# A change to a kernel

A Trainium2 kernel in raw Bass. Each change is traced through the code before it is run; then its result is given, and at the end why.

## The inputs

From the reference program:

~~~python
D_MODEL = 1024
BATCH = 1
SEQ = 256
DEPTH = 2
CTX_LEN = 256
GRID_W = 64
N_DIR = 2
N_BRANCH = 3
BRANCH_WIDTH = 512
RMS_EPS = 1e-6
NEG_INF = -1e30
RWKV_HEAD = 64
RWKV_HEADS = BRANCH_WIDTH // RWKV_HEAD
RWKV_DECAY_LORA = 64
RWKV_A_LORA = 64
RWKV_V_LORA = 32
RWKV_G_LORA = 128
RWKV_LNX_EPS = 64e-5
NA_HEAD = 64
NA_HEADS = BRANCH_WIDTH // NA_HEAD
NA_WIN_R = 8
NA_WIN_C = 16
NA_QC = 16
NA_BAND = NA_QC + NA_WIN_C
NA_NCB = GRID_W // NA_QC
MLSTM_HEADS = 4
MLSTM_DQK = 64
MLSTM_DV = BRANCH_WIDTH // MLSTM_HEADS
MLSTM_CHUNK = 64
GATE_CAP = 15.0
ROPE_ROT = MLSTM_DQK // 4
ROPE_BASE = 10000.0
N_EXPERTS = 64
TOP_K = 8
N_GROUPS = 8
TOPK_GROUPS = 4
D_EXPERT = 128
D_SHARED = 256
ROUTED_SCALE = 2.5
RWKV_COLS = 3 * BRANCH_WIDTH + N_DIR * RWKV_DECAY_LORA + N_DIR * RWKV_A_LORA + RWKV_G_LORA
NA_COLS = 3 * BRANCH_WIDTH
MLSTM_QK = MLSTM_HEADS * MLSTM_DQK
MLSTM_COLS = 2 * MLSTM_QK + 2 * BRANCH_WIDTH + 2 * N_DIR * MLSTM_HEADS
GATE_COLS = N_BRANCH * D_MODEL
~~~

The reference program's inputs, by name, type and shape:

~~~text
x: float32 [1, 256, 1024]
c: float32 [1, 1024]
ctx: float32 [1, 256, 1024]
c_ctx: float32 [1024]
w_ada: float32 [2, 1024, 6144]
b_ada: float32 [2, 6144]
norm1_g: float32 [2, 1024]
norm2_g: float32 [2, 1024]
w_in: float32 [2, 1024, 8080]
rw_mu: float32 [2, 1920]
rw_w0: float32 [2, 2, 512]
rw_w2: float32 [2, 2, 64, 512]
rw_a0: float32 [2, 2, 512]
rw_a2: float32 [2, 2, 64, 512]
rw_k_k: float32 [2, 512]
rw_k_a: float32 [2, 512]
rw_r_k: float32 [2, 8, 64]
rw_g2: float32 [2, 128, 512]
rw_lnx_g: float32 [2, 512]
rw_lnx_b: float32 [2, 512]
rw_v0: float32 [1, 512]
rw_v1: float32 [1, 512, 32]
rw_v2: float32 [1, 32, 512]
na_qn_g: float32 [2, 64]
na_kn_g: float32 [2, 64]
na_rpb: float32 [2, 8, 15, 31]
ml_i_bias: float32 [2, 2, 4]
ml_f_bias: float32 [2, 2, 4]
ml_norm_g: float32 [2, 512]
w_branch: float32 [2, 3, 512, 1024]
w_out: float32 [2, 1024, 1024]
moe_router: float32 [2, 1024, 64]
moe_bias: float32 [2, 64]
moe_w_gate: float32 [2, 64, 1024, 128]
moe_w_up: float32 [2, 64, 1024, 128]
moe_w_down: float32 [2, 64, 128, 1024]
sh_w_gate: float32 [2, 1024, 256]
sh_w_up: float32 [2, 1024, 256]
sh_w_down: float32 [2, 256, 1024]
~~~

## The kernel

This version passes the check below. Parts that the changes do not touch are left out, as marked.

~~~python
from contextlib import ExitStack
import numpy as np
import concourse.bass as bass
from concourse import mybir
F32 = mybir.dt.float32
U32 = mybir.dt.uint32
ALU = mybir.AluOpType
ACT = mybir.ActivationFunctionType
AX = mybir.AxisListType
P = 128
D = 1024
KD = D // P
SEQ = 256
CTX = 256
T = CTX + SEQ
DEPTH = 2
C = 512
KC = C // P
# ... lines 19 to 23 left out
ML_HEADS = 4
# ... lines 25 to 45 left out
R_T, K_T, V_T, WD_T, AD_T, GD_T, GATE_T = 0, 4, 8, 12, 13, 14, 15
NQ_T, NK_T, MQ_T, MK_T, MO_T = 0, 4, 8, 10, 12
PAR = {}
def _par_layout():
    at = 0
# ... lines 51 to 59 left out
    at = 0
# ... lines 61 to 69 left out
def constants():
    c = np.zeros((P, NCST), np.float32)
    def put(name, a):
        at, n = CST[name]
# ... lines 74 to 111 left out
    key, query = np.arange(P)[:, None], np.arange(P)[None, :]
# ... lines 113 to 117 left out
class Signal:
    def __init__(self, sem, base=0):
        self.sem = sem
        self.base = base
    def at(self, n):
        return self.base + n
    def advance(self, n):
        self.base += n
class Kit:
    def __init__(self, nc):
        self.nc, self.free, self.used, self.count = nc, [], [], 0
    def signals(self, *names, fresh=False):
        out = []
        for n in names:
            self.count += 1
            if fresh or not self.free:
                s = Signal(self.nc.alloc_semaphore(f"{n}_{self.count}"))
            else:
                s = self.free.pop(0)
            if not fresh:
                self.used.append(s)
            out.append(s)
        return out
# ... lines 141 to 143 left out
    def cst(self, name, rows=P):
        at, n = CST[name]
        return self.cst_sb[0:rows, at:at + n]
    def par(self, l, name, rows=P):
        at, n = PAR[name]
        return self.par_sb[0:rows, l * NPAR + at:l * NPAR + at + n]
# ... lines 150 to 154 left out
    at, g = {2: (1, "n1"), 3: (1, "n1"), 8: (4, "n2"), 9: (4, "n2")}[b]
# ... lines 156 to 182 left out
def stage_start(nc, k, x, h, pr):
# ... lines 184 to 189 left out
    with ExitStack() as ctx:
# ... lines 191 to 194 left out
        sg = ctx.enter_context(nc.sbuf_tensor("cv_sig", [P, KD, 2], F32))
# ... lines 196 to 201 left out
        with nc.Block(no_gpsimd_drain=True) as block:
            @block.sync
            def _(sp):
                sp.dma_start(cv[:], k.d_c).then_inc(cst_in.sem, 16)
                sp.dma_start(k.cst_sb[:], k.d_cst).then_inc(cst_in.sem, 16)
                sp.dma_start(k.par_sb[:], k.d_par).then_inc(cst_in.sem, 16)
                for i in range(2):
                    sp.dma_start(x[:, 4 * i:4 * i + 4], k.d_xin[:, 4 * i:4 * i + 4]).then_inc(x_in[i].sem, 16)
                for j in range(ADA_FIRST):
                    sp.dma_start(blocks[j], k.d_ada[0, j].rearrange("p (k n) -> p k n", k=KD)).then_inc(ada_in[j].sem, 16)
                load_projection(sp, k, 0, 0)
                load_projection(sp, k, 0, 1)
            @block.scalar
            def _(act):
                act.wait_ge(cst_in.sem, cst_in.at(48))
                act.activation(sg[:], cv[:], ACT.Sigmoid).then_inc(silu.sem, 1)
                for c in range(KD):
                    act.wait_ge(x_in[c // 4].sem, x_in[c // 4].at(16))
                    act.activation(tmp[:, c], x[:, c], ACT.Square).then_inc(sq_done.sem, 1)
                act.wait_ge(sum_done.sem, sum_done.at(1))
                act.activation(rstd[:], psS[:], ACT.Sqrt, scale=1.0 / D, bias=k.cst("eps")[:, 0:1]).then_inc(root_done.sem, 1)
                for j in range(ADA_FIRST):
                    act.wait_ge(block_done.sem, block_done.at(j + 1))
                    if j >= 2:
                        act.wait_ge(turned.sem, turned.at(j - 1))
                    act.activation(row[:, j % 2], ps[:, j % 2, 0:P], ACT.Copy).then_inc(row_out.sem, 1)
                act.wait_ge(scaled.sem, scaled.at(KD))
                act.wait_ge(ready.sem, ready.at(1))
                for c in range(KD):
                    act.activation(h[:, c, 0:CTX], tmp[:, c, 0:CTX], ACT.Identity, scale=k.mod[:, 0, 0, KD + c:KD + c + 1],
                                   bias=k.mod[:, 0, 0, c:c + 1])
            @block.tensor
            def _(pe):
                pe.wait_ge(cst_in.sem, cst_in.at(48))
                for c in range(KD):
                    pe.wait_ge(sq_done.sem, sq_done.at(c + 1))
# ... lines 238 to 255 left out
            def _(dve):
                dve.memset(ps[:], 0.0).then_inc(zeroed.sem, 1)
                dve.wait_ge(silu.sem, silu.at(1))
                dve.tensor_tensor(k.silu[:], sg[:], cv[:], ALU.mult).then_inc(silu.sem, 1)
                dve.wait_ge(root_done.sem, root_done.at(1))
                dve.reciprocal(rstd[:], rstd[:])
                dve.drain()
                for c in range(KD):
                    dve.tensor_tensor(tmp[:, c], x[:, c], rstd[:], ALU.mult).then_inc(scaled.sem, 1)
# ... lines 265 to 272 left out
                dve.memset(k.scratch[:, 0:1], 0.0).then_inc(ready.sem, 1)
# ... lines 274 to 282 left out
def stage_norm(nc, k, l, which, x, h, t0, x_home=None):
    sq_done, sum_done, root_done, scaled, h_done, x_saved = k.signals(
        "norm_sq", "norm_sum", "norm_root", "norm_scaled", "norm_h", "norm_x_saved")
    N = T - t0
    shift, scale = (0, 1) if which == 1 else (3, 4)
    with ExitStack() as ctx:
# ... lines 289 to 291 left out
        with nc.Block(no_gpsimd_drain=True) as block:
            if x_home is not None:
                @block.sync
                def _(sp):
                    load_projection(sp, k, l, 0)
                    load_projection(sp, k, l, 1)
                    sp.dma_start(x_home, x[:]).then_inc(x_saved.sem, 16)
                    sp.wait_ge(x_saved.sem, x_saved.at(16))
            @block.scalar
            def _(act):
                for c in range(KD):
                    act.activation(tmp[:, c, t0:T], x[:, c, t0:T], ACT.Square).then_inc(sq_done.sem, 1)
                act.wait_ge(sum_done.sem, sum_done.at(1))
                act.activation(rstd[:, t0:T], ps[:, 0:N], ACT.Sqrt, scale=1.0 / D, bias=k.cst("eps")[:, 0:1]
                               ).then_inc(root_done.sem, 1)
                for c in range(KD):
                    act.wait_ge(scaled.sem, scaled.at(c + 1))
                    for s in range(2):
                        if s * CTX >= t0:
                            last = act.activation(h[:, c, s * CTX:(s + 1) * CTX], tmp[:, c, s * CTX:(s + 1) * CTX],
                                                  ACT.Identity,
                                                  scale=k.mod[:, l, s, scale * KD + c:scale * KD + c + 1],
                                                  bias=k.mod[:, l, s, shift * KD + c:shift * KD + c + 1])
                    last.then_inc(h_done.sem, 1)
            @block.vector
            def _(dve):
                dve.wait_ge(root_done.sem, root_done.at(1))
                dve.reciprocal(rstd[:, t0:T], rstd[:, t0:T])
                dve.drain()
                for c in range(KD):
                    dve.tensor_tensor(tmp[:, c, t0:T], x[:, c, t0:T], rstd[:, t0:T], ALU.mult).then_inc(scaled.sem, 1)
            @block.tensor
            def _(pe):
                for c in range(KD):
                    pe.wait_ge(sq_done.sem, sq_done.at(c + 1))
                    last = pe.matmul(ps[:, 0:N], k.cst("ones"), tmp[:, c, t0:T], start=c == 0, stop=c == KD - 1)
                last.then_inc(sum_done.sem, 1)
# ... lines 329 to 332 left out
def stage_projection(nc, k, l, h, pr, pn, vna, vml):
# ... lines 334 to 336 left out
    late = {R_T + c for c in range(KC)} | {GD_T} | {16 + t for t in (*range(NQ_T, NQ_T + 4), MQ_T, MQ_T + 1, *range(MO_T, MO_T + 4))}
# ... lines 338 to 343 left out
    with ExitStack() as ctx:
# ... lines 345 to 352 left out
        with nc.Block(no_gpsimd_drain=True) as block:
            @block.sync
            def _(sp):
                def load_ada(a):
                    if a < NA:
                        if a >= 3:
                            sp.wait_ge(ada_summed.sem, ada_summed.at(a - 2))
                        sp.dma_start(aring[:, a % 3], k.d_ada[ada[a][0], ada[a][1]].rearrange("p (k n) -> p k n", k=KD)
                                     ).then_inc(ada_in[a % 3].sem, 16)
                sp.dma_start(k.d_h, h[:]).then_inc(h_saved.sem, 16)
                load_ada(0)
                load_ada(1)
                for j in range(2, NBLK):
                    load_ada(2 * j - 2)
                    sp.wait_ge(tile_done.sem, tile_done.at(4 * (j - 1)))
                    load_projection(sp, k, l, j)
                    load_ada(2 * j - 1)
                for a in range(2 * NBLK - 2, NA):
                    load_ada(a)
                sp.wait_ge(h_saved.sem, h_saved.at(16))
# ... lines 373 to 415 left out
            def _(act):
                def row_out(a):
                    act.wait_ge(ada_done.sem, ada_done.at(a + 1))
                    if a >= 2:
                        act.wait_ge(ada_turned.sem, ada_turned.at(a - 1))
                    act.activation(row[:, a % 2], psA[:, 0:P], ACT.Copy).then_inc(ada_out.sem, 1)
                for n in range(4 * NBLK):
                    act.wait_ge(tile_done.sem, tile_done.at(n + 1))
                    if n < 36:
                        dst = (pr if n < 16 else pn if n < 32 else vna)[:, n % (16 if n < 32 else 4), first(n):T]
                        act.activation(dst, ps[:, n % NB, first(n):T], ACT.Copy).then_inc(tile_out.sem, 1)
                    else:
                        act.activation(vml[:, n % 4, :, 0:P], ps[:, n % NB].rearrange("p (h v) -> p h v", h=ML_HEADS),
                                       ACT.Copy).then_inc(tile_out.sem, 1)
                    if NA and n % 2 and n > 1:
                        row_out(n // 2 - 1)
                if NA:
                    row_out(NA - 1)
            @block.vector
            def _(dve):
# ... lines 436 to 458 left out
                def finish(a):
# ... lines 460 to 466 left out
                    dve.memset(k.scratch[:, 0:1], 0.0).then_inc(ada_mod.sem, 1)
# ... lines 468 to 478 left out
def stage_attention(nc, k, l, pn, vna):
    qt0 = 0 if l == 0 else 2
    NP = HEADS // 2
# ... lines 482 to 490 left out
    with ExitStack() as ctx:
        def sb(name, shape):
            return ctx.enter_context(nc.sbuf_tensor(f"na_{name}{l}", shape, F32))
# ... lines 494 to 496 left out
        rk = sb("rk", [P, NP, T])
# ... lines 498 to 510 left out
        with nc.Block(no_gpsimd_drain=True) as block:
            @block.sync
            def _(sp):
                sp.dma_start(bias[:], k.d_nab[l].rearrange("p (h q n) -> p h q n", h=HEADS, q=2)
                             ).then_inc(bias_in.sem, 16)
            @block.scalar
            def _(act):
                for i in range(NP):
                    act.activation(ksq[:, i], pn[:, NK_T + i], ACT.Square).then_inc(sq_done.sem, 1)
                for i in range(NP):
                    act.wait_ge(ksum_ps.sem, ksum_ps.at(i + 1))
                    act.activation(rk[:, i], psS[:, i], ACT.Ln, scale=1.0 / HD, bias=k.cst("eps")[:, 0:1]
                                   ).then_inc(logged.sem, 1)
                act.wait_ge(qsum_ps.sem, qsum_ps.at(1))
                act.activation(rq[:, qt0:4], psQ[:, qt0:4], ACT.Ln, scale=1.0 / HD, bias=k.cst("eps")[:, 0:1]
                               ).then_inc(logged.sem, 1)
                for i in range(NP):
                    act.wait_ge(logged.sem, logged.at(i + 1))
                    act.activation(rk[:, i], rk[:, i], ACT.Exp, scale=-0.5).then_inc(rk_done.sem, 1)
                act.wait_ge(logged.sem, logged.at(NP + 1))
# ... lines 531 to 558 left out
            def _(dve):
# ... lines 560 to 566 left out
                for i in range(NP):
                    dve.wait_ge(rk_done.sem, rk_done.at(i + 1))
                    dve.scalar_tensor_tensor(out=pn[:, NK_T + i], in0=pn[:, NK_T + i], scalar=gain[:, 1:2],
                                             in1=rk[:, i], op0=ALU.mult, op1=ALU.mult).then_inc(normed.sem, 1)
# ... lines 571 to 588 left out
                def scaled(v):
# ... lines 590 to 603 left out
            def _(pe):
                for i in range(NP):
                    pe.wait_ge(sq_done.sem, sq_done.at(i + 1))
                    pe.matmul(psS[:, i], k.cst("blk"), ksq[:, i], start=True, stop=True).then_inc(ksum_ps.sem, 1)
# ... lines 608 to 658 left out
        for sg, n in zip((bias_in, sq_done, qsq_done, ksum_ps, qsum_ps, logged, rk_done, rq_done, normed, s_ps, s_out,
                          max_done, exp_done, t_done, pt_out, o_ps, o_scaled, o_turned, o_out),
                         (16, NP, NP, NP, 1, NP + 1, NP, 1, NP, NU, NU, NU, NU, 2 * NU, 2 * NU, 2 * NU, NU, NU, NU)):
            sg.advance(n)
def stage_mlstm(nc, k, l, pr, pn, vml, h1):
# ... lines 664 to 674 left out
    with ExitStack() as ctx:
        def sb(name, shape):
            return ctx.enter_context(nc.sbuf_tensor(f"ml_{name}{l}", shape, F32))
        def pp(name, shape):
            return ctx.enter_context(nc.psum_tensor(f"ml_{name}{l}", shape, F32))
# ... lines 680 to 696 left out
        sq = sb("sq", [P, ML_HEADS, 4, P])
# ... lines 698 to 702 left out
        psB = pp("psB", [P, 512])
# ... lines 704 to 724 left out
        with nc.Block(no_gpsimd_drain=True) as block:
            @block.sync
            def _(sp):
                for u in range(AHEAD_SLOTS):
                    load_gate(sp, k, l, u)
                sp.dma_start(mc[:], k.d_mlc).then_inc(cst_in.sem, 16)
                for u in range(AHEAD_SLOTS, AHEAD[l]):
                    load_gate(sp, k, l, u)
                sp.wait_ge(k.ahead_out.sem, k.ahead_out.at(HEAD + MID))
                sp.dma_start(k.d_gates[:, 0:HEAD + MID, c0:T], k.gates[:, 0:HEAD + MID]).then_inc(saved.sem, 16)
                sp.wait_ge(saved.sem, saved.at(16))
                sp.wait_ge(k.ahead_out.sem, k.ahead_out.at(NF))
                sp.dma_start(k.d_gates[:, HEAD + MID:NF, c0:T], k.gates[:, HEAD + MID:NF]).then_inc(saved.sem, 16)
                sp.wait_ge(saved.sem, saved.at(32))
            @block.gpsimd
            def _(pool):
                for d in range(2):
                    pool.memset(w[:, d], 0.0)
                pool.memset(vml[:, :, :, P:MV], 1.0).then_inc(zeroed.sem, 1)
            @block.scalar
            def _(act):
# ... lines 746 to 769 left out
                for u, (h, d) in enumerate(units):
# ... lines 771 to 783 left out
                    act.activation(bs[:, d, c0:T], psB[:, c0:T], ACT.Copy).then_inc(bs_done.sem, 1)
# ... lines 785 to 808 left out
            def _(dve):
# ... lines 810 to 833 left out
                dve.tensor_scalar(gc[:], g[:, 0:CTX], F[:, CTX - 1:CTX], None, ALU.add).then_inc(b_done.sem, 1)
# ... lines 835 to 895 left out
            def _(pe):
                for i in range(4):
                    if i >= 2:
                        pe.wait_ge(rot_done.sem, rot_done.at(i - 1))
                    pe.matmul(psT[:, i % 2, 0:SEQ], k.cst("perm"), pn[:, MQ_T + i, CTX:T],
# ... lines 901 to 915 left out
                def spread(u):
# ... lines 917 to 919 left out
                    pe.matmul(psB[:, c0:T], sel[:, d * 4 + h], b[:, c0:T], start=True, stop=True).then_inc(bb_done.sem, 1)
                def scores(h):
# ... lines 922 to 928 left out
                    for i in range(2):
                        last = pe.matmul(psA[:, 2, i * SEQ:(i + 1) * SEQ],
                                         pn[r:r + HD, kt, CTX + i * P:CTX + (i + 1) * P], pn[r:r + HD, qt, CTX:T],
# ... lines 932 to 963 left out
        for sg, n in zip((cap_in, tanh_done, sig_done, log_done, b_done, gt_ps, gt_done, rot_ps, rot_done, cst_in, zeroed,
# ... lines 965 to 967 left out
            sg.advance(n)
        for j, signal in enumerate(k.ahead_in):
            signal.advance(16 * len(range(j, AHEAD[l], AHEAD_SLOTS)))
        k.ahead_done.advance(AHEAD[l])
        k.ahead_out.advance(AHEAD[l])
def stage_rwkv_features(nc, k, l, pr, sg, aa, kk, ka, g):
    (w_in, mix_done, sum_done, own_done, shifted, act_done, lora_done, lora_out, vf_moved, kk_raw,
     ksq_done, ksum_done, kclamped, klogged, kroot_done, kk_done, ka_done) = k.signals(
        "rw_w_in", "rw_mix", "rw_shift_sum", "rw_shift_own", "rw_shifted", "rw_lora_in", "rw_lora", "rw_lora_out",
        "rw_vf", "rw_kk_raw", "rw_ksq", "rw_ksum", "rw_kclamped", "rw_klog", "rw_kroot", "rw_kk", "rw_ka")
    late = l == DEPTH - 1
    NS = 3
    order = [WD_T, AD_T, GD_T, *range(K_T, K_T + KC), *range(V_T, V_T + KC), *range(R_T, R_T + KC)]
# ... lines 981 to 983 left out
    def first(t):
        return CTX if late and (t == GD_T or R_T <= t < R_T + KC) else 0
# ... lines 986 to 990 left out
    with ExitStack() as ctx:
        def sb(name, shape):
            return ctx.enter_context(nc.sbuf_tensor(f"rf_{name}{l}", shape, F32))
# ... lines 994 to 998 left out
        sq = sb("sq", [P, KC, T])
# ... lines 1000 to 1008 left out
        with nc.Block(no_gpsimd_drain=True) as block:
            @block.sync
            def _(sp):
                sp.dma_start(lw[:], k.d_lora[l]).then_inc(w_in.sem, 16)
                if l:
                    sp.dma_start(vf[:], k.d_vf).then_inc(vf_moved.sem, 16)
                else:
                    sp.wait_ge(shifted.sem, shifted.at(VS + KC))
                    sp.dma_start(k.d_vf, pr[:, V_T:V_T + KC]).then_inc(vf_moved.sem, 16)
                    sp.wait_ge(vf_moved.sem, vf_moved.at(16))
            @block.scalar
            def _(act):
# ... lines 1021 to 1025 left out
                def job(n):
                    kind, d, c = jobs[n]
                    act.wait_ge(lora_done.sem, lora_done.at(n + 1))
                    if kind == "w":
                        last = act.activation(sg[:, d, c], ps[:, n % 4], ACT.Sigmoid,
                                              bias=k.par(l, "w0")[:, d * KC + c:d * KC + c + 1])
                    elif kind == "a":
                        last = act.activation(aa[:, d, c], ps[:, n % 4], ACT.Sigmoid,
                                              bias=k.par(l, "a0")[:, d * KC + c:d * KC + c + 1])
# ... lines 1035 to 1038 left out
                    else:
                        last = act.activation(vs[:, c], ps[:, n % 4], ACT.Sigmoid, bias=k.par(l, "v0")[:, c:c + 1])
# ... lines 1041 to 1055 left out
                for c in range(KC):
                    act.wait_ge(kclamped.sem, kclamped.at(c + 1))
                    act.activation(sq[:, c], sq[:, c], ACT.Ln).then_inc(klogged.sem, 1)
                for c in range(KC):
                    act.wait_ge(klogged.sem, klogged.at(c + 1))
                    act.activation(sq[:, c], sq[:, c], ACT.Exp, scale=-0.5).then_inc(kroot_done.sem, 1)
            @block.gpsimd
            def _(pool):
                for c in range(KC):
                    pool.wait_ge(shifted.sem, shifted.at(KS + c + 1))
                    pool.tensor_scalar(ka[:, c], pr[:, K_T + c], k.par(l, "ka")[:, c:c + 1], None, ALU.mult)
                    pool.wait_ge(kk_raw.sem, kk_raw.at(c + 1))
                    pool.tensor_scalar(pr[:, K_T + c], pr[:, K_T + c], oka[:, c:c + 1], None, ALU.mult
                                       ).then_inc(ka_done.sem, 1)
            @block.vector
            def _(dve):
                mu = k.par(l, "mu")
                dve.tensor_scalar(m1[:], mu, -1.0, 1.0, ALU.mult, ALU.add)
                dve.tensor_scalar(oka[:], k.par(l, "ka"), -1.0, 1.0, ALU.mult, ALU.add)
# ... lines 1075 to 1087 left out
                def raw(c):
                    dve.tensor_scalar(kk[:, c], pr[:, K_T + c], k.par(l, "kk")[:, c:c + 1], None, ALU.mult
                                      ).then_inc(kk_raw.sem, 1)
                def square(c):
                    dve.tensor_tensor(sq[:, c], kk[:, c], kk[:, c], ALU.mult).then_inc(ksq_done.sem, 1)
                def clamp(c):
                    dve.wait_ge(ksum_done.sem, ksum_done.at(c + 1))
                    dve.tensor_scalar(sq[:, c], psK[:, c], 1e-24, None, ALU.max).then_inc(kclamped.sem, 1)
# ... lines 1096 to 1116 left out
                if l:
                    dve.wait_ge(vf_moved.sem, vf_moved.at(16))
                    for c in range(KC):
                        dve.tensor_tensor(vf[:, c], vf[:, c], pr[:, V_T + c], ALU.subtract)
# ... lines 1121 to 1125 left out
                    for c in range(KC):
                        dve.tensor_tensor(pr[:, V_T + c], pr[:, V_T + c], vf[:, c], ALU.add)
                for c in range(KC):
                    dve.wait_ge(kroot_done.sem, kroot_done.at(c + 1))
                    dve.tensor_tensor(kk[:, c], kk[:, c], sq[:, c], ALU.mult).then_inc(kk_done.sem, 1)
                dve.wait_ge(ka_done.sem, ka_done.at(KC))
            @block.tensor
            def _(pe):
                pe.wait_ge(w_in.sem, w_in.at(16))
                pe.wait_ge(act_done.sem, act_done.at(2))
                for n, (kind, d, c) in enumerate(jobs):
                    if n == 8:
                        for i in range(KC):
                            pe.wait_ge(ksq_done.sem, ksq_done.at(i + 1))
                            pe.matmul(psK[:, i], k.cst("blk"), sq[:, i], start=True, stop=True).then_inc(ksum_done.sem, 1)
# ... lines 1141 to 1150 left out
                    elif kind == "v1":
                        pe.wait_ge(shifted.sem, shifted.at(VS + KC))
                        for i in range(KC):
                            last = pe.matmul(ps[0:32, n % 4], v1[:, i], pr[:, V_T + i], start=i == 0, stop=i == KC - 1)
# ... lines 1155 to 1158 left out
                    last.then_inc(lora_done.sem, 1)
        for x, n in zip((w_in, mix_done, sum_done, own_done, shifted, act_done, lora_done, lora_out, vf_moved, kk_raw,
                         ksq_done, ksum_done, kclamped, klogged, kroot_done, kk_done, ka_done),
                        (16, 1, NT, NT, NT, 2, len(jobs), len(jobs), 16, KC, KC, KC, KC, KC, KC, KC, KC)):
            x.advance(n)
def stage_rwkv_scan(nc, k, l, pr, pn, sg, aa, kk, ka, y):
    names = ("gates", "exps", "feats", "mats", "turned", "masked", "parts", "tok", "cmask", "x", "xi", "nn", "nout",
             "rhs", "rhsout", "u", "uout", "sy", "yout", "state")
    per_step = dict(gates=1, exps=1, feats=1, mats=1, turned=1, masked=1, parts=1, tok=1, cmask=3, x=6, xi=6, nn=5,
                    nout=5, rhs=1, rhsout=1, u=1, uout=1, sy=1, yout=1, state=1)
    sem = [dict(zip(names, k.signals(*[f"scan{d}_{n}" for n in names]))) for d in range(2)]
    NCH = SEQ // L
    NST = T // L
    late = l == DEPTH - 1
    outs = range(NCH if late else 0, NST)
    with ExitStack() as ctx:
        def sb(name, shape):
            return [ctx.enter_context(nc.sbuf_tensor(f"sc_{name}{l}{d}", shape, F32)) for d in range(2)]
        sgs = sb("sgs", [P, KC, L])
        F = sb("F", [P, KC, L])
        E = sb("E", [P, KC, L])
        R = sb("R", [P, KC, L])
# ... lines 1181 to 1189 left out
        at = sb("at", [P, KC, L])
        cm = [pr[:, WD_T:WD_T + 3].rearrange("p a (b c n) -> p (a b) c n", b=2, c=KC),
              ctx.enter_context(nc.sbuf_tensor(f"sc_cm{l}", [P, 6, KC, L], F32))[:]]
        N = sb("N", [P, KC, L])
# ... lines 1194 to 1198 left out
        S = sb("S", [P, KC, L])
# ... lines 1200 to 1218 left out
        def w(eng, d, name, n, count=1):
            s = sem[d][name]
            eng.wait_ge(s.sem, s.at(count + n * per_step[name]))
# ... lines 1222 to 1224 left out
        with nc.Block(no_gpsimd_drain=True) as block:
            @block.scalar
            def _(act):
# ... lines 1228 to 1235 left out
                def step(n):
# ... lines 1237 to 1241 left out
                    for m in range(1, 6):
# ... lines 1243 to 1255 left out
                        if m <= 2 and n + 1 < NST:
# ... lines 1257 to 1259 left out
                        act.activation(uv[d][0:HD, 0:HEADS:2], psU[d][0:HD], ACT.Copy)
                        act.activation(uv[d][HD:P, 1:HEADS:2], psU[d][HD:P], ACT.Copy).then_inc(sem[d]["uout"].sem, 1)
                    for d in range(2):
                        if n in outs:
                            w(act, d, "sy", n)
                            act.activation(y[:, d, :, columns(d, n)], psY[d], ACT.Copy
                                           ).then_inc(sem[d]["yout"].sem, 1)
                for d in range(2):
                    exponentials(d, 0)
                for n in range(NST):
                    step(n)
            def operands(eng, d, n):
                col = columns(d, n)
                o_ra = ra[n % 2][d]
                w(eng, d, "exps", n)
                eng.tensor_tensor(bb[d][:], kk[:, :, col], aa[:, d, :, col], ALU.mult)
                eng.tensor_tensor(kd[d][:], ka[:, :, col], aa[:, d, :, col], ALU.mult)
                eng.drain()
                eng.tensor_tensor(kd[d][:], kd[d][:], pr[:, K_T:K_T + KC, col], ALU.add)
                eng.tensor_tensor(o_ra[:, :, 0], pr[:, R_T:R_T + KC, col], ex[d][:, 0], ALU.mult)
                eng.tensor_tensor(o_ra[:, :, 1], kk[:, :, col], ex[d][:, 1], ALU.mult)
                eng.drain()
                for o, e in ((hat, 2), (pri, 3)):
                    eng.tensor_tensor(o[d][:, :, 0], bb[d][:], ex[d][:, e], ALU.mult)
                    eng.tensor_tensor(o[d][:, :, 1], kd[d][:], ex[d][:, e], ALU.mult)
                    last = eng.tensor_tensor(o[d][:, :, 2], bb[d][:], ex[d][:, e], ALU.mult)
                last.then_inc(sem[d]["feats"].sem, 1)
            @block.gpsimd
            def _(pool):
# ... lines 1289 to 1294 stand in the diff
                    dve.memset(S[d][:], 0.0).then_inc(sem[d]["state"].sem, 1)
                    dve.memset(k.scratch[:, d:d + 1], 0.0).then_inc(sem[d]["yout"].sem, 1)
                dve.drain()
                def cumulate(d, n):
                    col = columns(d, n)
                    dve.tensor_copy(sgs[d][:], sg[:, d, :, col])
                    dve.tensor_copy(vst[d][:], pr[:, V_T:V_T + KC, col])
                    dve.drain()
                    dve.tensor_tensor_scan(F[d][:].rearrange("p c n -> p (c n)"), k.cst("reset"),
# ... lines 1304 to 1314 left out
                def first_mask(d, n):
                    w(dve, d, "mats", n)
# ... lines 1317 to 1323 left out
                def step(n):
# ... lines 1325 to 1342 left out
                    for m in range(1, 6):
# ... lines 1344 to 1346 left out
                        if m <= 2 and n + 1 < NST:
# ... lines 1348 to 1354 left out
                    for d in range(2):
                        if n + 1 < NST:
# ... lines 1357 to 1359 left out
                    if n + 1 < NST:
# ... lines 1361 to 1379 left out
                for n in range(NST):
                    step(n)
            @block.tensor
            def _(pe):
                heads = [(h, h // 2, (h % 2) * HD) for h in range(HEADS)]
                def matrices(n):
                    for d in range(2):
# ... lines 1387 to 1393 left out
                        last.then_inc(sem[d]["mats"].sem, 1)
                def step(n):
# ... lines 1396 to 1445 left out
                    if n + 1 < NST:
# ... lines 1447 to 1464 left out
                                                 start=False, stop=hp == KC - 1)
                        last.then_inc(sem[d]["sy"].sem, 1)
                matrices(0)
                for n in range(NST):
                    step(n)
        for d in range(2):
            for n in names:
                if n == "yout":
# ... lines 1473 to 1496 stand in the diff
                    dve.tensor_tensor(y[:, 0, c, t0:T], y[:, 0, c, t0:T], y[:, 1, c, t0:T], ALU.add).then_inc(y_sum.sem, 1)
                for c in range(KC):
                    dve.wait_ge(mean_ps.sem, mean_ps.at(c + 1))
# ... lines 1500 to 1518 stand in the diff
                    dve.tensor_tensor(y[:, 0, c, t0:T], y[:, 0, c, t0:T], t1[:, c], ALU.add)
                    dve.drain()
                    dve.tensor_tensor(pr[:, R_T + c, t0:T], y[:, 0, c, t0:T], g[:, c, t0:T], ALU.mult
                                      ).then_inc(out_done.sem, 1)
            @block.scalar
            def _(act):
                for c in range(KC):
                    act.wait_ge(cen.sem, cen.at(c + 1))
                    act.activation(sq[:, c], y[:, 0, c, t0:T], ACT.Square).then_inc(sq_done.sem, 1)
                for c in range(KC):
                    act.wait_ge(var_ps.sem, var_ps.at(c + 1))
                    act.activation(root[:, c], psV[:, c, 0:N], ACT.Ln, scale=1.0 / HD, bias=k.cst("eps")[:, 1:2]
                                   ).then_inc(logged.sem, 1)
                for c in range(KC):
                    act.wait_ge(logged.sem, logged.at(c + 1))
                    act.activation(root[:, c], root[:, c], ACT.Exp, scale=-0.5).then_inc(root_done.sem, 1)
                for c in range(KC):
                    act.wait_ge(scaled.sem, scaled.at(c + 1))
                    act.activation(y[:, 0, c, t0:T], y[:, 0, c, t0:T], ACT.Identity, scale=k.par(l, "lg")[:, c:c + 1],
# ... lines 1538 to 1543 stand in the diff
                        pe.wait_ge(cen.sem, cen.at(c - 1))
                    pe.matmul(psM[:, c % 2, 0:N], k.cst("blk"), y[:, 0, c, t0:T], start=True, stop=True
                              ).then_inc(mean_ps.sem, 1)
# ... lines 1547 to 1560 stand in the diff
    (bw0, bw1, gw0, gw1, wo_in, x_in, hx_in, g_done, g_out, y_done, y_out, merged, o_done, x_done, ahead_in) = k.signals(
        "mg_b_in0", "mg_b_in1", "mg_g_in0", "mg_g_in1", "mg_wo_in", "mg_x_in", "mg_hx_in", "mg_gate", "mg_gate_out", "mg_y",
        "mg_y_out", "mg_merged", "mg_o", "mg_x", "mg_ahead_in")
    b_in, g_in = (bw0, bw1), (gw0, gw1)
    NG, NB = 3 * KD, 3 * KC
    A = AHEAD[l]
    M0 = A // 3
    with ExitStack() as ctx:
        ring = ctx.enter_context(nc.sbuf_tensor(f"mg_ring{l}", [P, 2, NG + NB, P], F32))
# ... lines 1570 to 1576 left out
        branch = (lambda c: pr[:, R_T + c, t0:T], lambda c: pn[:, NQ_T + c, t0:T], lambda c: pn[:, MO_T + c, t0:T])
        with nc.Block(no_gpsimd_drain=True) as block:
# ... lines 1579 to 1640 left out
            def _(act):
                for m in range(KD):
                    if m:
                        act.wait_ge(merged.sem, merged.at(m))
                    if m == 0:
                        act.wait_ge(ahead_in.sem, ahead_in.at(16))
                    for b in range(3):
                        u = 3 * m + b
                        if u < A:
                            act.activation(gate[:, b, 0:N], ahead[:, u], ACT.Sigmoid).then_inc(g_out.sem, 1)
                        else:
                            act.wait_ge(g_done.sem, g_done.at(u - A + 1))
                            act.activation(gate[:, b, 0:N], psG[:, b, 0:N], ACT.Sigmoid).then_inc(g_out.sem, 1)
            @block.vector
            def _(dve):
# ... lines 1656 to 1664 left out
                for m in range(KD):
                    dve.wait_ge(o_done.sem, o_done.at(m + 1))
                    for s in range(2):
                        if s * CTX >= t0:
                            last = dve.scalar_tensor_tensor(
                                out=x[:, m, s * CTX:(s + 1) * CTX], in0=psO[:, m % 2, s * CTX - t0:(s + 1) * CTX - t0],
                                scalar=k.mod[:, l, s, 2 * KD + m:2 * KD + m + 1], in1=x[:, m, s * CTX:(s + 1) * CTX],
                                op0=ALU.mult, op1=ALU.add)
                    last.then_inc(x_done.sem, 1)
        for s, n in zip((bw0, bw1, gw0, gw1, wo_in, x_in, hx_in, g_done, g_out, y_done, y_out, merged, o_done, x_done, ahead_in),
                        (64, 64, 16 * len(range(M0 + M0 % 2, KD, 2)), 16 * len(range(M0 + (M0 + 1) % 2, KD, 2)),
                         16, 16, 16, 24 - A, 24, 24, 24, 8, 8, 8, 16)):
            s.advance(n)
# ... lines 1678 to 1686 left out
def stage_moe(nc, k, l, x, t0, gj, ring, h):
    N = T - t0
    NTT = N // P
    NE, GS = E_ROUTED, E_ROUTED // GROUPS
    NH, NP, NU, UNITS = expert_units(l)
# ... lines 1692 to 1694 left out
    (wr_in, sw_in, scored, score_out, picked, mask_ps, mask_out, rank_ps, keyed, key_ps, ordered, order_ps, order_out,
     ht_ps, ht_out, ht_moved, gu_done, sig_done, act_done, d_done, x_done, listed, list_ps, count_ps, gj_done) = k.signals(
# ... lines 1697 to 1699 left out
    loop = k.signals(*[f"xp_w{j}" for j in range(RING)], *[f"xp_g{j}" for j in range(AHEAD)],
                     *[f"xp_st{j}" for j in range(OUT)], fresh=True)
    w_in, g_in, stored = loop[0:RING], loop[RING:RING + AHEAD], loop[RING + AHEAD:]
    (table, rows_clear, waited, turned, xt_out, xg_done, xs_done, xa_done, flipped, flip_out, y_done, out0, out1, next_list,
     next_ps, next_out) = k.signals("xp_table", "xp_clear", "xp_waited", "xp_turned", "xp_xt", "xp_gu", "xp_sig", "xp_act", "xp_flip",
                          "xp_flip_out", "xp_y", "xp_out0", "xp_out1", "xp_next", "xp_next_ps", "xp_next_out", fresh=True)
    with ExitStack() as ctx:
        def sb(name, shape, dt=F32):
            return ctx.enter_context(nc.sbuf_tensor(f"rt_{name}{l}", shape, dt))
        xg = sb("xg", [P, AHEAD, D])
        xt = sb("xt", [P, 2, KD, SLOTS])
        sg = sb("sg", [P, 2, P])
# ... lines 1712 to 1740 left out
        key = sb("key", [P, 1])
# ... lines 1742 to 1785 left out
        with nc.Block() as block:
# ... lines 1787 to 1816 left out
            def _(pool):
                pool.memset(k.scratch[:, 0:1], 0.0).then_inc(y_done.sem, NU)
                pool.memset(k.scratch[:, 1:2], 0.0).then_inc(turned.sem, AHEAD)
                pool.memset(k.scratch[:, 2:3], 0.0).then_inc(out0.sem, 1)
                pool.memset(k.scratch[:, 3:4], 0.0).then_inc(out1.sem, 1)
# ... lines 1822 to 1975 left out
            def _(act):
# ... lines 1977 to 1989 left out
                with act.Fori(0, R) as r:
# ... lines 1991 to 1998 left out
                    def sigmoid(u):
                        act.wait_ge(xg_done.sem, n_at(r, u) + 1)
                        act.activation(sg[:, u % 2], psG[:, u % 2, 0:P], ACT.Sigmoid).then_inc(xs_done.sem, 1)
# ... lines 2002 to 2015 left out
            def _(dve):
# ... lines 2017 to 2089 left out
                dve.tensor_scalar(key[:], rank[:, N - 1:N], float(NE), k.cst("ecol"), ALU.mult, ALU.subtract)
                dve.drain()
                dve.tensor_scalar(dg[:], k.cst("ident", NE)[:, 0:NE], key[0:NE], None, ALU.mult).then_inc(keyed.sem, 1)
# ... lines 2093 to 2099 left out
                dve.tensor_scalar(gt, psKey, key[:], None, ALU.is_gt)
# ... lines 2101 to 2159 left out
                for c in range(KD):
                    dve.wait_ge(d_done.sem, d_done.at(c + 1))
                    for s in range(2):
                        if s * CTX >= t0:
                            last = dve.scalar_tensor_tensor(
                                out=x[:, c, s * CTX:(s + 1) * CTX], in0=psY[:, c % 2, s * CTX - t0:(s + 1) * CTX - t0],
                                scalar=k.mod[:, l, s, 5 * KD + c:5 * KD + c + 1], in1=x[:, c, s * CTX:(s + 1) * CTX],
# ... lines 2167 to 2169 left out
                with dve.Fori(0, R) as r:
                    def activate(u):
                        dve.wait_ge(xs_done.sem, n_at(r, u) + 1)
                        dve.tensor_tensor(sg[:, u % 2], sg[:, u % 2], psG[:, u % 2, 0:P], ALU.mult)
                        dve.drain()
                        dve.tensor_tensor(a[:, u % 2], sg[:, u % 2], psG[:, u % 2, P:2 * P], ALU.mult
# ... lines 2176 to 2211 left out
        for s, n in zip((wr_in, sw_in, scored, score_out, picked, mask_ps, mask_out, rank_ps, keyed, key_ps, ordered,
# ... lines 2213 to 2215 left out
            s.advance(n)
def stage_combine(nc, k, l, x, t0, gj):
    N = T - t0
# ... lines 2219 to 2221 left out
    y_in = k.signals(*[f"cb_y{j}" for j in range(SL)])
    summed, turned, x_done, out_done = k.signals("cb_summed", "cb_turned", "cb_x", "cb_out")
    with ExitStack() as ctx:
# ... lines 2225 to 2228 left out
        with nc.Block() as block:
            @block.sync
            def _(sp):
                for m in range(NL):
                    if m >= SL:
                        sp.wait_ge(summed.sem, summed.at(PER * (m - SL + 1)))
                    sp.dma_start(yg[:, m % SL], d_y[m // (NL // NTT), m % (NL // NTT)]).then_inc(y_in[m % SL].sem, 16)
                if l == DEPTH - 1:
                    sp.wait_ge(x_done.sem, x_done.at(NTT))
                    sp.dma_start(k.d_out, x[:, :, CTX:T]).then_inc(out_done.sem, 16)
                    sp.wait_ge(out_done.sem, out_done.at(16))
            @block.vector
            def _(dve):
                def residual(tt):
                    dve.wait_ge(turned.sem, turned.at(tt + 1))
                    s = (t0 + tt * P) // CTX
# ... lines 2245 to 2269 left out
            def _(pe):
                for tt in range(NTT):
                    pe.wait_ge(summed.sem, summed.at(8 * (tt + 1)))
                    if tt >= 2:
                        pe.wait_ge(x_done.sem, x_done.at(tt - 1))
                    for c in range(KD):
                        last = pe.transpose(ps[:, tt % 2, c], acc[:, tt % 2, c * P:(c + 1) * P], k.cst("ident"))
                    last.then_inc(turned.sem, 1)
        for j in range(SL):
            y_in[j].advance(16 * NL // SL)
        for s, n in zip((summed, turned, x_done, out_done), (8 * NTT, NTT, NTT, 16 * (l == DEPTH - 1))):
            s.advance(n)
def hybrid_backbone_kernel(nc, d):
    k = Kit(nc)
    k.d_cst, k.d_par, k.d_mlc, k.d_xin, k.d_c, k.d_ada = (d[n] for n in ("cst", "par", "mlc", "xin", "c", "ada"))
# ... lines 2285 to 2292 left out
    with ExitStack() as top:
        def keep(name, shape, dt=F32):
            return top.enter_context(nc.sbuf_tensor(name, shape, dt))
        k.cst_sb = keep("cst", [P, NCST])
        k.par_sb = keep("par", [P, DEPTH * NPAR])
        k.mod = keep("mod", [P, DEPTH, 2, 6 * KD])
        k.scratch = keep("scratch", [P, 8])
        k.silu = keep("cv_silu", [P, KD, 2])
        k.win_in = k.signals("win_in0", "win_in1", fresh=True)
        k.ahead_in = k.signals("ahead_in0", "ahead_in1", fresh=True)
        k.ahead_done, k.ahead_out = k.signals("ahead_done", "ahead_out", fresh=True)
        pn = keep("pn", [P, 16, T])
        x = pn[:, NK_T:NK_T + KD]
        for l in range(DEPTH):
            t0 = 0 if l < DEPTH - 1 else CTX
            with ExitStack() as lay:
                pr = lay.enter_context(nc.sbuf_tensor(f"pr{l}", [P, 16, T], F32))
                with ExitStack() as mix:
# ... lines 2311 to 2313 left out
                    with nc.sbuf_tensor(f"win_ring{l}", [P, 2, KD, 512], F32) as win_ring:
# ... lines 2315 to 2326 left out
                with ExitStack() as rw:
                    def big(name, shape):
                        return rw.enter_context(nc.sbuf_tensor(f"{name}{l}", shape, F32))
                    sg = big("decay", [P, 2, KC, T])
                    aa = big("aa", [P, 2, KC, T])
                    kk = big("kkn", [P, KC, T])
                    ka = big("kka", [P, KC, T])
                    g = big("gg", [P, KC, T])
                    stage_rwkv_features(nc, k, l, pr, sg, aa, kk, ka, g)
# ... lines 2336 to 2342 stand in the diff
                    k.end_stage()
            NTT = (T - t0) // P
            with nc.sbuf_tensor(f"gj{l}", [P, NTT * 8], F32) as gj:
                with nc.sbuf_tensor(f"moe_ring{l}", [P, RING, 3 * KD, P], F32) as ring:
                    h = ring[:, RING - 4:RING - 2].rearrange("p s c n -> p (s c n)")[:, 0:KD * T].rearrange(
                        "p (c t) -> p c t", c=KD)
                    stage_norm(nc, k, l, 2, x, h, t0)
                    k.end_stage()
# ... lines 2351 to 2354 left out
def layout(i):
# ... lines 2356 to 2368 left out
    r, kk, v, lora, nq, nk_, nv, mq, mk, mv, mo, gates = [w[:, :, o[j]:o[j + 1]] for j in range(12)]
    gt = np.zeros((DEPTH, D, P), f)
    gt[:, :, 0:8], gt[:, :, 32:40] = gates[:, :, 0:8], gates[:, :, 8:16]
    blocks = [r, kk, v, np.concatenate([lora, gt], -1), nq, nk_, np.concatenate([mq, mk], -1), mo, nv, mv]
# ... lines 2373 to 2379 left out
    par = []
    for l in range(DEPTH):
        ib, fb = np.zeros((P, 1), f), np.zeros((P, 1), f)
        ib[0:8, 0], fb[32:40, 0] = a["ml_i_bias"][l].reshape(8), a["ml_f_bias"][l].reshape(8)
        par += [tiles(a["norm1_g"][l]), tiles(a["norm2_g"][l]), tiles(a["b_ada"][l]), tiles(a["rw_mu"][l]),
# ... lines 2385 to 2388 left out
    out["par"] = np.concatenate(par, 1)
# ... lines 2390 to 2432 left out
~~~

## The check

Each version is built for the chip and then run in the instruction-level simulator with its race detector on. The run must end, and the outputs must be finite and agree with the reference within bounds. A version can fail by a data race, a semaphore race, a deadlock, NaN or inf, wrong values, a read of memory that it has not written, or a refusal by the build. The simulator fills memory that was never written with NaN and refuses most reads of bytes that still belong to an earlier tile. The race detector takes semaphore waits and drains, with what follows from them, as order. Queue order serves between TensorE's matmuls and transposes, except in the row-tile case below; on another engine it does not order a compute instruction's write after an earlier compute instruction's read, whatever the distance. It also counts as data races, when nothing orders them, two engines on one PSUM bank and 32-partition quadrant, reads included; two matmuls from different row tiles of one tiling mode into one bank and quadrant; and two Pool instructions in which different Q7 cores both read or both write the same 16 partitions, the cores being counted from each operand's start partition. A wait on an engine's compute instruction covers its earlier compute instructions. Most reads of SBUF or PSUM bytes last written under another tensor's name are refused, padding included.

## Change 1, to the kernel above

~~~diff
--- before.py
+++ after.py
@@ -1289,6 +1289,22 @@
                 for n in range(1, NST):
                     for d in range(2):
                         operands(pool, d, n)
+                for d in range(2):
+                    w(pool, d, "mats", NST - 1)
+                b0 = CTX if late else 0
+                for c in range(KC):
+                    both, key = aa[:, 0, c, b0:T], pr[:, K_T + c, b0:T]
+                    pool.tensor_tensor(both, both, aa[:, 1, c, b0:T], ALU.add)
+                    pool.drain()
+                    pool.tensor_tensor(both, both, ka[:, c, b0:T], ALU.mult)
+                    pool.drain()
+                    pool.tensor_tensor(both, both, key, ALU.add)
+                    pool.drain()
+                    pool.tensor_tensor(both, both, key, ALU.add)
+                    pool.drain()
+                    pool.tensor_scalar(both, both, k.par(l, "rk")[:, c:c + 1], None, ALU.mult)
+                    pool.drain()
+                    pool.tensor_tensor(kk[:, c, b0:T], both, pr[:, R_T + c, b0:T], ALU.mult)
             @block.vector
             def _(dve):
                 for d in range(2):
@@ -1473,24 +1489,20 @@
                     sem[d][n].advance(y_read(NST))
                 else:
                     sem[d][n].advance(per_step[n] * NST + (n == "state"))
-def stage_rwkv_readout(nc, k, l, pr, aa, ka, g, y):
-    (y_sum, mean_ps, cen, sq_done, var_ps, logged, root_done, both_a, bon_in, bon_ps, bon_out, scaled, affine, out_done) = \
-        k.signals("ro_ysum", "ro_mean", "ro_centred", "ro_sq", "ro_var", "ro_log", "ro_root", "ro_both_a", "ro_bonus_in",
-                  "ro_bonus", "ro_bonus_out", "ro_scaled", "ro_affine", "ro_out")
+def stage_rwkv_readout(nc, k, l, pr, bonus, g, y):
+    (y_sum, mean_ps, cen, sq_done, var_ps, logged, root_done, bon_ps, bon_out, scaled, affine, out_done) = k.signals(
+        "ro_ysum", "ro_mean", "ro_centred", "ro_sq", "ro_var", "ro_log", "ro_root", "ro_bonus", "ro_bonus_out", "ro_scaled",
+        "ro_affine", "ro_out")
     t0 = 0 if l == 0 else CTX
     N = T - t0
     with ExitStack() as ctx:
         def sb(name, n):
             return ctx.enter_context(nc.sbuf_tensor(f"ro_{name}{l}", [P, n, N], F32))
-        sq, root, bon, t1 = sb("sq", KC), sb("root", KC), sb("bon", KC), sb("t1", KC)
+        sq, root, t1 = sb("sq", KC), sb("root", KC), sb("t1", KC)
         psM = ctx.enter_context(nc.psum_tensor(f"ro_psM{l}", [P, 2, 512], F32))
         psV = ctx.enter_context(nc.psum_tensor(f"ro_psV{l}", [P, KC, 512], F32))
         psB = ctx.enter_context(nc.psum_tensor(f"ro_psB{l}", [P, 2, 512], F32))
         with nc.Block(no_gpsimd_drain=True) as block:
-            @block.gpsimd
-            def _(pool):
-                for c in range(KC):
-                    pool.tensor_tensor(t1[:, c], aa[:, 0, c, t0:T], aa[:, 1, c, t0:T], ALU.add).then_inc(both_a.sem, 1)
             @block.vector
             def _(dve):
                 for c in range(KC):
@@ -1500,19 +1512,11 @@
                     dve.scalar_tensor_tensor(out=y[:, 0, c, t0:T], in0=psM[:, c % 2, 0:N], scalar=-1.0 / HD,
                                              in1=y[:, 0, c, t0:T], op0=ALU.mult, op1=ALU.add).then_inc(cen.sem, 1)
                 for c in range(KC):
-                    dve.wait_ge(both_a.sem, both_a.at(c + 1))
-                    dve.tensor_tensor(t1[:, c], t1[:, c], ka[:, c, t0:T], ALU.mult)
-                    dve.drain()
-                    dve.scalar_tensor_tensor(out=t1[:, c], in0=pr[:, K_T + c, t0:T], scalar=2.0, in1=t1[:, c],
-                                             op0=ALU.mult, op1=ALU.add)
-                    dve.drain()
-                    dve.scalar_tensor_tensor(out=bon[:, c], in0=t1[:, c], scalar=k.par(l, "rk")[:, c:c + 1],
-                                             in1=pr[:, R_T + c, t0:T], op0=ALU.mult, op1=ALU.mult).then_inc(bon_in.sem, 1)
+                    dve.wait_ge(bon_ps.sem, bon_ps.at(c + 1))
+                    dve.tensor_tensor(t1[:, c], psB[:, c % 2, 0:N], pr[:, V_T + c, t0:T], ALU.mult).then_inc(bon_out.sem, 1)
                 for c in range(KC):
                     dve.wait_ge(root_done.sem, root_done.at(c + 1))
                     dve.tensor_tensor(y[:, 0, c, t0:T], y[:, 0, c, t0:T], root[:, c], ALU.mult).then_inc(scaled.sem, 1)
-                    dve.wait_ge(bon_ps.sem, bon_ps.at(c + 1))
-                    dve.tensor_tensor(t1[:, c], psB[:, c % 2, 0:N], pr[:, V_T + c, t0:T], ALU.mult).then_inc(bon_out.sem, 1)
                 for c in range(KC):
                     dve.wait_ge(affine.sem, affine.at(c + 1))
                     dve.drain()
@@ -1538,6 +1542,13 @@
                                    bias=k.par(l, "lb")[:, c:c + 1]).then_inc(affine.sem, 1)
             @block.tensor
             def _(pe):
+                def bonus_sum(c):
+                    if c >= 2:
+                        pe.wait_ge(bon_out.sem, bon_out.at(c - 1))
+                    pe.matmul(psB[:, c % 2, 0:N], k.cst("blk"), bonus[:, c, t0:T], start=True, stop=True
+                              ).then_inc(bon_ps.sem, 1)
+                bonus_sum(0)
+                bonus_sum(1)
                 for c in range(KC):
                     pe.wait_ge(y_sum.sem, y_sum.at(c + 1))
                     if c >= 2:
@@ -1547,14 +1558,9 @@
                 for c in range(KC):
                     pe.wait_ge(sq_done.sem, sq_done.at(c + 1))
                     pe.matmul(psV[:, c, 0:N], k.cst("blk"), sq[:, c], start=True, stop=True).then_inc(var_ps.sem, 1)
-                for c in range(KC):
-                    pe.wait_ge(bon_in.sem, bon_in.at(c + 1))
-                    if c >= 2:
-                        pe.wait_ge(bon_out.sem, bon_out.at(c - 1))
-                    pe.matmul(psB[:, c % 2, 0:N], k.cst("blk"), bon[:, c], start=True, stop=True
-                              ).then_inc(bon_ps.sem, 1)
-        for x in (y_sum, mean_ps, cen, sq_done, var_ps, logged, root_done, both_a, bon_in, bon_ps, bon_out, scaled, affine,
-                  out_done):
+                bonus_sum(2)
+                bonus_sum(3)
+        for x in (y_sum, mean_ps, cen, sq_done, var_ps, logged, root_done, bon_ps, bon_out, scaled, affine, out_done):
             x.advance(KC)
 def stage_merge(nc, k, l, pr, pn, x, h, t0, x_source):
     N = T - t0
@@ -2336,7 +2342,7 @@
                     k.end_stage()
                     stage_rwkv_scan(nc, k, l, pr, pn, sg, aa, kk, ka, sg)
                     k.end_stage()
-                    stage_rwkv_readout(nc, k, l, pr, aa, ka, g, sg)
+                    stage_rwkv_readout(nc, k, l, pr, kk, g, sg)
                     k.end_stage()
                 with nc.sbuf_tensor(f"h2_{l}", [P, KD, T], F32) as h:
                     stage_merge(nc, k, l, pr, pn, x, h, t0, k.d_x if l else k.d_xin)
~~~

### Trace

1. The diff, hunk by hunk.
 - Scan, Pool: two waits on `mats`, then per `c` a chain in place on `aa[:, 0, c, b0:T]`, and a final write to `kk[:, c, b0:T]` that reads `pr[:, R_T + c]`.
 - Readout head: `both_a` and `bon_in` go, `bon` goes, and the Pool block goes.
 - Readout DVE: the bonus arithmetic goes. The `psB` times V product moves before the `root_done` loop.
 - Readout PE: `bonus_sum(0)` and `(1)` run first, `(2)` and `(3)` last, reading `bonus`.
 - Advance list and call: `bonus` is `kk`.

2. Can the in-place write of `aa` or `kk` overtake a reader in the scan? `operands` reads `kk[:, :, col]`, `aa[:, d, :, col]` and `ka`. Pool queue order does not order a write after an earlier read. The wait `w(pool, d, "mats", NST - 1)` asks for `at(1 + (NST - 1) * 1)`, which is base + NST. PE runs `matrices(0)` and, under `if n + 1 < NST`, the later ones, each ending in `last.then_inc(sem[d]["mats"].sem, 1)`, so NST increments per d arrive. That `matrices(n)` waits on `feats` stands in lines left out, but the operands it multiplies are those `feats` publishes. The `feats` increment sits on the last instruction of `operands`, and a wait on it covers the earlier reads, those of Pool's own step NST-1 included. The index-0 operands lie under the same chain. Both d are awaited before any write, so d=1 readers of `aa` and `kk` are done as well.

3. Does the arithmetic keep its value? Before: (a0 + a1) * ka + 2 * key, times rk, times r. After: a0 + a1, times ka, plus key, plus key, times rk, times r. These are equal apart from rounding. `b0` is 0 for l=0 and CTX for l=1, the same as `t0` in the readout. R, K and `ka` are written by the features stage. The `cm` scratch takes tiles 12 to 14 of `pr`, while R is 0 to 3, K is 4 to 7 and V is 8 to 11, so none is overwritten by it.

4. Are the new Pool operands legal, and is each chain ordered? All operands are SBUF fp32 starting at partition 0. The scalar `k.par(l, "rk")[:, c:c + 1]` is a [P, 1] pointer, the form Pool already takes for `ka` in features. A `pool.drain()` stands between each dependent pair: add, drain, mult, drain, add, drain, add, drain, scale, drain, final mult. All operands start at the same partition, so each Q7 core keeps its own 16 partitions. The next `c` uses other slices. No fault is in the chain.

5. Does the new readout order stall? PE: `bonus_sum(0)` and `(1)` wait on nothing and fill psB banks 0 and 1. The mean loop needs `y_sum` and, from c=2, `cen.at(c - 1)`. DVE performs the `y_sum` and `cen` loops before any bonus wait. DVE then takes bonus 0 and 1, giving `bon_out` 1 and 2, and stops for `bon_ps.at(3)`. PE goes through the psV loop, needing `sq_done` 1 to 4, which ACT gives from `cen` 1 to 4. Then `bonus_sum(2)` waits `bon_out.at(1)` and `bonus_sum(3)` waits `bon_out.at(2)`, both met. DVE resumes, and the `root_done` loop follows from `var_ps`. There is no cycle.

6. Are psB and `t1` safe? Banks are psM 2 + psV 4 + psB 2 = 8. Bank 0 of psB is rewritten only after `bon_out` 1, bank 1 after `bon_out` 2. `t1[:, c]` is written in the bonus loop and read after `dve.drain()` in the last loop. `y[:, 0, c]` is untouched by the bonus. Each of the 12 remaining signals counts KC = 4, so `advance(KC)` matches: `bon_ps` gets 2 + 2, `bon_out` 4.

7. What orders Pool's final `kk` write before PE's read in the next block? The writer is `pool.tensor_tensor(kk[:, c, b0:T], both, pr[:, R_T + c, b0:T], ALU.mult)`, with no `then_inc`. The readers are `pe.matmul(psB[:, c % 2, 0:N], k.cst("blk"), bonus[:, c, t0:T], ...)`; inside `bonus_sum` there is only the `bon_out` wait for c >= 2, which concerns psB. So everything depends on the end of the scan's block, which opens with `nc.Block(no_gpsimd_drain=True)`.

8. Does that block end cover Pool? By its name the option omits the Pool drain. Other engines do leave bare final writes to it: ACT's `h` writes in `stage_start` carry no increment. Pool never does. In features, DVE ends on `dve.wait_ge(ka_done.sem, ka_done.at(KC))` with no instruction after it, a wait useful only to hold the block end until Pool has finished. The old scan's Pool work was observed through `feats`, and the old readout's through `both_a`. A Pool instruction merely issued before a barrier is not complete: the Trainium skill's PSUM page states that a sequencer-only instruction waits for dispatch, not completion, and that a standalone completion signal needs a drain.

9. Running the last trips by hand. For c=0, 1, 2 the `kk` write precedes the drains of the next `c`, so it is complete when Pool reaches the block end. For c=3 the `pool.drain()` stands before the final multiply and none follows. So `kk[:, 3, b0:T]` (512 columns at l=0, 256 at l=1) may be in flight past the block end. PE reads it in `bonus_sum(3)`. That matmul waits `bon_out.at(2)`, raised by DVE, whose chain goes back to PE and DVE work on `y` and to slices 0 and 1 of `kk`. No wait in that chain is raised by the Pool instruction in question. Distance in time is no order for the detector.

10. Is there a second exposure of the same instruction? It also reads `pr[:, R_T + 3, b0:T]`, which the readout's DVE overwrites under `out_done`. That pair is unordered for the same reason, and comes later than the PE read.

11. Weighing. Arithmetic, counts, PSUM slots and waits inside both blocks hold. The unclosed place is the last Pool write of `kk[:, 3]` against `bonus_sum(3)`, where the removed `both_a` and `bon_in` waits have no successor and the block end omits the Pool drain. The remaining doubt is what the block end emits for Pool, since its code is not printed; the trailing `ka_done` wait speaks against cover. The forecast is a data race in SBUF.

Verdict before the run: it fails with a data race (chance of passing: 20 in 100).

### Result

The version failed with a data race.

~~~text
RaceCondition: Single-core race (core 0)
READ(kkn0) without proper synchronization with prior op WRITE(kkn0) which is Pool instruction #194, but this READ is only synchronized with Pool instructions through #193.
Prior Instruction I-4378 :  PL TensorTensor out=[dt.float32@kkn0_set+1536:[[2048, 128], [1, 512]]] in=[dt.float32@aa0_set+1536:[[4096, 128], [1, 512]], dt.float32@pr0_set+1536:[[8192, 128], [1, 512]]] op=AluOpType.mult 
Current Instruction I-8609 :  PE Matmult wait:S[start_scaled_19]>=67 out=[dt.float32@ro_psB0_set+512:[[1024, 128], [1, 512]]] in=[dt.float32@kkn0_set+1536:[[2048, 128], [1, 512]], dt.float32@cst_set+256:[[2889, 128], [1, 128]]] start_tensor_calc=True stop_tensor_calc=True tile_size=(128, 128) tile_position=(0, 0)  update:S[ml_gates_saved_79]++1
~~~

## Trying a fix

Step 9 found it. Pool #194 is the undrained c=3 multiply into kk, named by offset 1536 of kkn0; the last drain covers only through #193. The unsynchronized matmul is bonus_sum(3), psB offset 512. A final pool.drain() before the block end also closes step 10's R_T read.

~~~diff
--- before.py
+++ after.py
@@ -1306,4 +1306,5 @@
                     pool.drain()
                     pool.tensor_tensor(kk[:, c, b0:T], both, pr[:, R_T + c, b0:T], ALU.mult)
+                pool.drain()
             @block.vector
             def _(dve):
~~~

The message credits Pool's work through #193, which is what the last drain covered, so the block end passes a drain on to PE. One more drain after the loop should carry #194, its write of kk and its read of R_T + 3. No count and no space changes. The risk left is a second fault later in the readout or in layer 1, which the first stop hid; the waits recounted there hold. Chance of passing: 91 in 100.

The patched version passed the check.

The pass confirms that a drain after the last multiply is enough for the block end to carry Pool's write to PE, and no second fault showed; the patched version was not run on a chip. It cures the fault. An increment on the multiply, awaited in `bonus_sum(3)` and before the DVE write of `pr[:, R_T + 3]`, would be another mend.

## Why change 1 failed

The deciding rule comes from the message and the pass together: the end of a block opened with `no_gpsimd_drain=True` passes on what Pool has already drained, but not an instruction issued after its last drain whose completion no engine has awaited. Before the change, increments that another engine awaited, `feats` in the scan and `both_a` in the readout, covered Pool's last work.

On a chip nothing orders the pair either, so stale data is possible. The one short multiply would probably land long before PE reads it, but that is timing only and was not run.

The trace in hindsight. The forecast was right. Step 9 decided it, and the patched version bears it out.

Step 8's "Pool never does" claims more than is printed, since most of the Pool block of `stage_moe` is left out. Its reading of the block end was a guess from the option's name and the trailing `ka_done` wait; the runs settle it, and show that a drain by Pool itself suffices without such a wait. Step 2 rested partly on left-out lines, the `feats` wait in `matrices` and the later calls to it.

The second exposure in step 10, the Pool read of `pr[:, R_T + 3]` against DVE's write, had the same cause and did not show in the patched version, where the last drain covers it too. That version's pass also supports steps 3 to 6 in the simulator.

To carry over. When work moves to Pool at the end of a block opened with `no_gpsimd_drain=True` and its semaphores are dropped, check that its very last instruction, not only the earlier loop trips, is followed by a Pool drain before the block end, or carries a completion signal that is awaited before another engine reads or overwrites what it wrote, or overwrites what it read.
